# A change to a kernel

A Trainium2 kernel in Tile. Each change is traced through the code before it is run; then its result is given, and at the end why.

## The inputs

From the reference program:

~~~python
D_MODEL = 1024
BATCH = 1
SEQ = 1024
DEPTH = 2
GRID_W = 64
CTX_LEN = 256
BR_W = 512
D_A = BR_W
N_A = 64
H_A = D_A // N_A
R_DECAY = 64
R_ICLR = 64
GN_EPS = 64e-5
D_B = BR_W
CONV_K = 3
H_C = 4
DH_C = 64
DV_C = 2 * DH_C
D_QC = H_C * 2 * DH_C
D_C = H_C * DV_C
Q_BLOCK = 128
ROPE_BASE = 10000.0
N_BRANCH = 3
RMS_EPS = 1e-6
IN_WIDTHS = (D_A, D_A, D_A, R_DECAY, R_DECAY, R_ICLR, R_ICLR, D_A,
             D_B, D_B, D_B, D_B,
             D_QC, D_QC, D_C, D_C,
             N_BRANCH * D_MODEL)
N_IN = 4 * D_A + 2 * R_DECAY + 2 * R_ICLR + 4 * D_B + 2 * D_QC + 2 * D_C + N_BRANCH * D_MODEL
kernel_name = "hybrid_rwkv7_shortconv_diffattn_prefix_dit"
_drawn_inputs = setup_inputs
def setup_inputs(seed: int = 0) -> dict:
    key = jax.random.key(seed)
    ks = jax.random.split(key, 26)
    L, D = DEPTH, D_MODEL
    def nrm(k, shape, scale):
        return jax.random.normal(k, shape, jnp.float32) * scale
    return {
        "x": nrm(ks[0], (BATCH, SEQ, D), 1.0),
        "c": nrm(ks[1], (BATCH, D), 1.0),
        "ctx": nrm(ks[2], (BATCH, CTX_LEN, D), 1.0),
        "c_ctx": nrm(ks[3], (D,), 1.0),
        "w_mod": nrm(ks[4], (L, D, 3 * D), 0.5 * D ** -0.5),
        "b_mod": nrm(ks[5], (L, 3 * D), 0.02),
        "norm_g": 1.0 + nrm(ks[6], (L, D), 0.02),
        "w_in": nrm(ks[7], (L, D, N_IN), D ** -0.5),
        "decay_w0": jax.random.uniform(ks[8], (L, 2, D_A), jnp.float32, -5.0, 1.0),
        "decay_up": nrm(ks[9], (L, 2, R_DECAY, D_A), 0.1 * R_DECAY ** -0.5),
        "iclr_a0": nrm(ks[10], (L, 2, D_A), 0.5),
        "iclr_up": nrm(ks[11], (L, 2, R_ICLR, D_A), 0.1 * R_ICLR ** -0.5),
        "k_k": 0.85 + nrm(ks[12], (L, D_A), 0.05),
        "k_a": 1.0 + nrm(ks[13], (L, D_A), 0.05),
        "r_k": nrm(ks[14], (L, H_A, N_A), 0.1),
        "gn_g": 1.0 + nrm(ks[15], (L, D_A), 0.02),
        "gn_b": nrm(ks[16], (L, D_A), 0.02),
        "conv_w": nrm(ks[17], (L, CONV_K, D_B), CONV_K ** -0.5),
        "conv_b": nrm(ks[18], (L, D_B), 0.02),
        "qk_norm_g": 1.0 + nrm(ks[19], (L, 2, DH_C), 0.02),
        "lambda_qk": nrm(ks[20], (L, 4, DH_C), 0.1),
        "subln_g": 1.0 + nrm(ks[21], (L, DV_C), 0.02),
        "w_branch": nrm(ks[22], (L, N_BRANCH, BR_W, D), BR_W ** -0.5),
        "w_out": nrm(ks[23], (L, D, D), D ** -0.5),
    }
def setup_inputs(seed=0):
    import zlib
    import numpy as np
    out = dict(_drawn_inputs(seed))
    spreads = {}
    factors = {'norm_g': 4.55,
     'decay_up': 52.409,
     'iclr_up': 7.914,
     'k_k': 59.08,
     'k_a': 37.131,
     'gn_g': 64.0,
     'gn_b': 64.0,
     'conv_b': 43.564,
     'qk_norm_g': 26.201,
     'lambda_qk': 8.0,
     'subln_g': 64.0,
     'iclr_a0': 3.448}
    for name, (base, spread) in spreads.items():
        noise = np.random.default_rng([zlib.crc32(name.encode()), seed]).standard_normal(out[name].shape)
        drawn = base * np.exp(spread * noise) if base else spread * noise
        out[name] = __import__('jax').numpy.asarray(drawn.astype(out[name].dtype))
    for name, factor in factors.items():
        out[name] = (out[name] * factor).astype(out[name].dtype)
    return out
~~~

## The kernel

This version passes the check below. Parts that the changes do not touch are left out, as marked.

~~~python
import math
from contextlib import ExitStack
import concourse.bass as bass
import concourse.tile as tile
from concourse import mybir
from concourse._compat import with_exitstack
F32 = mybir.dt.float32
F32R = mybir.dt.float32r
I32 = mybir.dt.int32
AF = mybir.ActivationFunctionType
ALU = mybir.AluOpType
AX = mybir.AxisListType
PSUM = bass.MemoryType.PSUM
DRAM = bass.MemoryType.DRAM
NL = 2
T = 1280
TL = 1024
GROUPS = {True: [(0, 512), (512, 512), (1024, 256)], False: [(0, 512), (512, 512)]}
KAPPA = math.exp(-0.5)
FTH = 1
B_LW, B_KR, B_V, B_QD, B_KD, B_VD, B_UC, B_GZ, B_ZA, B_ZC, B_G = 0, 1, 5, 7, 9, 11, 13, 17, 21, 23, 25
V_W0, V_A0, V_KK, V_KA, V_RK, V_GG, V_GB, V_CW, V_CB, V_NG, V_BM, V_SG, NV = (
    0, 8, 16, 20, 24, 28, 32, 36, 48, 52, 60, 84, 85)
C_ID, C_BO, C_CM, C_MASK, C_ONE, C_SELB, C_SEL, C_E, C_J, NCONST = (
    0, 128, 256, 384, 512, 544, 672, 674, 930, 1058)
@with_exitstack
def tile_backbone(ctx: ExitStack, tc: tile.TileContext, xT_in, cond_in, w_mod, vecs, w_in, d_up, a_up,
                  qkg, lqk, w_br, w_out, consts, rope, out):
    nc = tc.nc
    te, ve, se, gp, dma = nc.tensor, nc.vector, nc.scalar, nc.gpsimd, nc.sync
    def pool(name, bufs=1, space=None, es=ctx):
        kw = {} if space is None else {"space": space}
        return es.enter_context(tc.tile_pool(name=name, bufs=bufs, **kw))
    const = pool("const")
    small = pool("small")
    big = pool("big")
    wp = pool("wp")
    dr = pool("dr", space=DRAM)
    pjs = [pool("pj", bufs=2, space=PSUM)]
    pjn = [0]
    def pj_tile():
        pjn[0] += 1
        return pjs[pjn[0] // 2 % len(pjs)].tile([128, 512], F32, tag="pj", name="pjt")
    cst = const.tile([128, NCONST], F32, name="cst")
    dma.dma_start(out=cst, in_=consts)
    ident = cst[:, C_ID:C_ID + 128]
    bones = cst[:, C_BO:C_BO + 128]
    cmat = cst[:, C_CM:C_CM + 128]
    mask = cst[:, C_MASK:C_MASK + 128]
    one32 = cst[:, C_ONE:C_ONE + 32]
    selb = cst[:, C_SELB:C_SELB + 128]
    jrev = cst[:, C_J:C_J + 128]
    sel2 = cst[:, C_SEL:C_SEL + 2]
    eye4 = cst[:, C_E:C_E + 256].rearrange("p (i m) -> p i m", m=8)
    eps = const.tile([128, 4], F32, name="eps")
    for i, v in enumerate((1e-6, 1e-12, 64e-5, 0.5)):
        ve.memset(eps[:, i:i + 1], v)
    rst = const.tile([128, 8, 64], F32, name="rst")
    ve.memset(rst, 1.0)
    ve.memset(rst[:, :, 0:1], 0.0)
    sc32 = const.tile([128, 8, 32], F32, name="sc32")
    ve.memset(sc32, 0.0)
    def dtile(shape, name):
        return dr.tile(shape, F32, name=name)
    x_dr = [xT_in] + [[dtile([128, T], f"x{l}_{k}") for k in range(8)] for l in range(1, NL)]
    kr_dr = [dtile([20, 128, 8, 128], f"kr{l}") for l in range(NL)]
    bk_dr = [dtile([20, 128, 8, 128], f"bk{l}") for l in range(NL)]
    v_dr = [[dtile([T, 512], f"v{l}_{d}") for d in range(2)] for l in range(NL)]
    bv_dr = [[dtile([128, T], f"bv{l}_{p}") for p in range(4)] for l in range(NL)]
    q_dr = [[dtile([128, T], f"q{l}_{h}") for h in range(4)] for l in range(NL)]
    k_dr = [[dtile([128, T], f"k{l}_{h}") for h in range(4)] for l in range(NL)]
# ... lines 72 to 77 left out
    o_dr = [[dtile([128, T], f"o{l}_{h}") for h in range(4)] for l in range(NL)]
    hTh = [None]
    hTl = [None]
    def big_pair(nm):
        hi = big.tile([128, 8, T], F32R, tag="bigh", name=nm + "h")
        lo = big.tile([128, 8, T], F32R, tag="bigl", name=nm + "l")
        return hi, lo
    def split(hi, lo, src):
        se.copy(out=hi, in_=src)
        ve.tensor_tensor(out=lo, in0=src, in1=hi, op=ALU.subtract)
    def wblock(src, nk=8):
        res = []
        for q in range(nk // 4):
            raw = wp.tile([128, 4, 256], F32, tag="wraw", name="wraw", bufs=2)
            dma.dma_start(out=raw, in_=src[:, 4 * q:4 * q + 4, :])
            hi = wp.tile([128, 4, 256], F32R, tag="whi", name="whi", bufs=3)
            lo = wp.tile([128, 4, 256], F32R, tag="wlo", name="wlo", bufs=3)
            split(hi, lo, raw)
            res.append((hi, lo))
        return res
    def mm3(ps, terms):
        n = 3 * len(terms)
        c = 0
        for (sh, sl), (mh, ml) in terms:
            for a, b in ((sh, mh), (sh, ml), (sl, mh)):
                te.matmul(out=ps, lhsT=a, rhs=b, start=(c == 0), stop=(c == n - 1))
                c += 1
    def cm_group(w, j, mov, t0, n):
        ps = pj_tile()
        terms = []
        for k in range(4 * len(w)):
            hi, lo = w[k // 4]
            s = slice(128 * j, 128 * j + 128)
            terms.append(((hi[:, k % 4, s], lo[:, k % 4, s]),
                          (mov[0][:, k, t0:t0 + n], mov[1][:, k, t0:t0 + n])))
        mm3(ps[:, :n], terms)
        return ps[:, :n]
    def cm_block(w, j, mov, groups, cb):
        for t0, n in groups:
            cb(cm_group(w, j, mov, t0, n), t0, n)
    def tm_block(w, pairs, cb):
        for i0 in pairs:
            ps = pj_tile().rearrange("p (e f) -> p e f", e=2)
            for e in range(2):
                t0 = (i0 + e) * 128
                terms = []
                for k in range(8):
                    hi, lo = w[k // 4]
                    terms.append(((hTh[0][:, k, t0:t0 + 128], hTl[0][:, k, t0:t0 + 128]),
                                  (hi[:, k % 4, :], lo[:, k % 4, :])))
                mm3(ps[:, e, :], terms)
            cb(ps, i0)
    def rsqrt_to(o, src, scale, ei, tmp):
        se.activation(out=tmp, in_=src, func=AF.Ln, scale=scale, bias=0.0 if ei is None else eps[:, ei:ei + 1])
        se.activation(out=o, in_=tmp, func=AF.Exp, scale=-0.5)
    def newton(rs, x, scale, tmp):
        ve.tensor_tensor(out=tmp, in0=rs, in1=rs, op=ALU.mult)
        ve.scalar_tensor_tensor(out=tmp, in0=x, scalar=-0.5 * scale, in1=tmp, op0=ALU.mult, op1=ALU.mult)
        ve.scalar_tensor_tensor(out=rs, in0=tmp, scalar=1.5, in1=rs, op0=ALU.add, op1=ALU.mult)
    def rsqrt_small(o, x, tmp):
        ve.tensor_scalar(out=tmp.bitcast(I32), in0=x.bitcast(I32), scalar1=1, scalar2=None, op0=ALU.logical_shift_right)
        ve.tensor_scalar(out=o.bitcast(I32), in0=tmp.bitcast(I32), scalar1=-1.0, scalar2=float(0x5f3759df),
                         op0=ALU.mult, op1=ALU.add)
        for _ in range(3):
            newton(o, x, 1.0, tmp)
    ones_t = const.tile([128, 128], F32, name="ones_t")
    ve.memset(ones_t, 1.0)
    cond = const.tile([128, 8, 2], F32, name="cond")
    cth = const.tile([128, 8, 2], F32, name="cth")
    dma.dma_start(out=cond, in_=cond_in)
    se.activation(out=cth, in_=cond, func=AF.Tanh, scale=0.5)
    ve.tensor_scalar(out=cth, in0=cth, scalar1=0.5, scalar2=0.5, op0=ALU.mult, op1=ALU.add)
    ve.tensor_tensor(out=sc32[:, :, 0:2], in0=cth, in1=cond, op=ALU.mult)
    vec, modT, G, up, hv = [], [], [], [], []
    for l in range(NL):
        vec.append(small.tile([128, NV], F32, name=f"vec{l}"))
        dma.dma_start(out=vec[l], in_=vecs[l])
        modT.append(small.tile([128, 24, 2], F32, name=f"modT{l}"))
        G.append(small.tile([128, 8, 2], F32, name=f"G{l}"))
        hv.append(small.tile([128, NV], F32, name=f"hv{l}"))
        ve.tensor_scalar(out=hv[l], in0=vec[l], scalar1=0.5, scalar2=None, op0=ALU.mult)
    def mod_stage(l, blocks):
        for b in blocks:
            ps = pj_tile()
            for q in range(2):
                raw = wp.tile([128, 4, 256], F32, tag="wraw", name="wraw", bufs=2)
                dma.dma_start(out=raw, in_=w_mod[l, b, :, 4 * q:4 * q + 4, :])
                for g in range(4):
                    te.matmul(out=ps[32 * g:32 * g + 32, 0:256], lhsT=sc32[:, 4 * q + g, :], rhs=raw[:, g, :],
                              start=(q == 0), stop=(q == 1), skip_group_check=True)
            mr = small.tile([128, 256], F32, tag="mr", name="mr", bufs=1)
            ve.tensor_copy(out=mr, in_=ps[:, 0:256])
            pm = pj_tile()
            for j in range(2):
                te.matmul(out=pm[:, 2 * j:2 * j + 2], lhsT=mr[:, 128 * j:128 * j + 128], rhs=sel2, start=True, stop=True)
            bm = vec[l][:, V_BM + 2 * b:V_BM + 2 * b + 2].unsqueeze(2).to_broadcast([128, 2, 2])
            m = modT[l][:, 2 * b:2 * b + 2, :]
            ve.tensor_tensor(out=m, in0=pm[:, 0:4].rearrange("p (j c) -> p j c", c=2), in1=bm, op=ALU.add)
            if 4 <= b < 8:
                ng = vec[l][:, V_NG + 2 * b - 8:V_NG + 2 * b - 6].unsqueeze(2).to_broadcast([128, 2, 2])
                ve.scalar_tensor_tensor(out=G[l][:, 2 * b - 8:2 * b - 6, :], in0=m, scalar=1.0, in1=ng, op0=ALU.add,
                                        op1=ALU.mult)
            elif b >= 8:
                ve.tensor_scalar(out=m, in0=m, scalar1=0.5, scalar2=None, op0=ALU.mult)
    def norm_stage(l, xt, xtok0, groups, sp, pps):
        for t0, n in groups:
            ci = 1 if t0 >= TL else 0
            ps = pps.tile([128, 512], F32, tag="st", name="st")
            for k in range(8):
                sq = sp.tile([128, 512], F32, tag="sq", name="sq", bufs=2)
                se.activation(out=sq[:, :n], in_=xt[k][:, t0:t0 + n], func=AF.Square)
                g = k % 4
                te.matmul(out=ps[32 * g:32 * g + 32, :n], lhsT=one32, rhs=sq[:, :n], start=(k < 4), stop=(k >= 4),
                          skip_group_check=True)
            st = sp.tile([128, 512], F32, tag="sts", name="sts", bufs=2)
            ve.tensor_copy(out=st[:, :n], in_=ps[:, :n])
            ps2 = pps.tile([128, 512], F32, tag="st", name="st")
            te.matmul(out=ps2[:, :n], lhsT=selb, rhs=st[:, :n], start=True, stop=True)
            rs = sp.tile([128, 512], F32, tag="rs", name="rs", bufs=2)
            ve.tensor_scalar(out=st[:, :n], in0=ps2[:, :n], scalar1=1.0 / 1024, scalar2=1e-6, op0=ALU.mult, op1=ALU.add)
            t = sp.tile([128, 512], F32, tag="ht", name="ht", bufs=3)
            rsqrt_to(rs[:, :n], st[:, :n], 1.0, None, t[:, :n])
            newton(rs[:, :n], st[:, :n], 1.0, t[:, :n])
            for k in range(8):
                t = sp.tile([128, 512], F32, tag="ht", name="ht", bufs=3)
                ve.scalar_tensor_tensor(out=t[:, :n], in0=xt[k][:, t0:t0 + n], scalar=G[l][:, k, ci:ci + 1],
                                        in1=rs[:, :n], op0=ALU.mult, op1=ALU.mult)
                sh = modT[l][:, k, ci:ci + 1]
                se.activation(out=hTh[0][:, k, t0:t0 + n], in_=t[:, :n], func=AF.Identity, bias=sh)
                ve.scalar_tensor_tensor(out=hTl[0][:, k, t0:t0 + n], in0=t[:, :n], scalar=sh,
                                        in1=hTh[0][:, k, t0:t0 + n], op0=ALU.add, op1=ALU.subtract)
    lam = [None]
    dd_all = [None]
    def proj_stage(l):
        full = l < NL - 1
        gall, gq = GROUPS[True], GROUPS[full]
        tall = list(range(0, 10, 2))
        tq = tall if full else list(range(0, 8, 2))
        hT = (hTh[0], hTl[0])
        es = ExitStack()
        p1 = pool("p1", es=es)
        ps = pool("p1s", bufs=2, space=PSUM, es=es)
        def t512(tag, bufs=2, n=512, dt=F32):
            return p1.tile([128, n], dt, tag=tag, name=tag, bufs=bufs)
        low = [[p1.tile([128, T], F32R, tag=f"low{i}{d}", name=f"low{i}{d}") for d in range(2)] for i in range(2)]
        w = wblock(w_in[l, B_LW])
        for i in range(2):
            def cb_low(p, t0, n):
                tl = t512("sq")
                se.activation(out=tl[:, :n], in_=p, func=AF.Copy if i else AF.Tanh)
                ll = t512("lol", dt=F32R, bufs=1)
                for d in range(2):
                    h = slice(64 * d, 64 * d + 64)
                    o = slice(64 - 64 * d, 128 - 64 * d)
                    se.copy(out=low[i][d][h, t0:t0 + n], in_=tl[h, :n])
                    ve.tensor_tensor(out=ll[h, :n], in0=tl[h, :n], in1=low[i][d][h, t0:t0 + n], op=ALU.subtract)
                    gp.dma_start(out=low[i][d][o, t0:t0 + n], in_=ll[h, :n])
            cm_block(w, i, hT, gall, cb_low)
        oka = p1.tile([128, 4], F32, tag="oka", name="oka")
        ve.tensor_scalar(out=oka, in0=hv[l][:, V_KA:V_KA + 4], scalar1=-1.0, scalar2=1.0, op0=ALU.mult, op1=ALU.add)
        def streams(pr, t0, n, uh, ul, ksb, kk, r):
            nc_ = n // 64
            for d in range(2):
                c0 = (1280 - t0 - n) // 64 if d else (0 if t0 >= TL else 4 + t0 // 64)
                rev = (lambda a: a[:, :n][:, ::-1]) if d else (lambda a: a[:, :n])
                c3 = lambda a: rev(a).rearrange("p (c t) -> p c t", t=64)
                f3 = lambda a: a[:, :n].rearrange("p (c t) -> p c t", t=64)
                tws = []
                for i, o in enumerate((V_W0, V_A0)):
                    pw = ps.tile([128, 512], F32, tag="pw", name="pw")
                    h = slice(64 * d, 64 * d + 64)
                    te.matmul(out=pw[:, :n], lhsT=uh[:, 2 * i + d, :], rhs=low[i][d][:, t0:t0 + n], start=True, stop=False)
                    te.matmul(out=pw[:, :n], lhsT=ul[h, 2 * i + d, :], rhs=low[i][d][h, t0:t0 + n], start=False, stop=True)
                    tw = t512(f"tw{i}", bufs=1)
                    c = o + 4 * d + pr
                    se.activation(out=tw[:, :n], in_=rev(pw), func=AF.Tanh, scale=0.5, bias=hv[l][:, c:c + 1])
                    tws.append(tw)
                tw, ta = tws
                se.activation(out=tw[:, :n], in_=tw[:, :n], func=AF.Identity, scale=0.5, bias=eps[:, 3:4])
                af = t512("af", bufs=1)
                se.activation(out=af[:, :n], in_=ta[:, :n], func=AF.Identity, scale=hv[l][:, V_KA + pr:V_KA + pr + 1],
                              bias=oka[:, pr:pr + 1])
                cs = t512("cs", bufs=1)
                ve.tensor_tensor_scan(out=cs[:, :n], data0=rst.rearrange("p c t -> p (c t)")[:, :n], data1=tw[:, :n],
                                      initial=0.0, op0=ALU.mult, op1=ALU.add)
                ce = p1.tile([128, 8, 65], F32, tag="ce", name="ce", bufs=1)
                gp.memset(ce[:, :, 0:1], 1.0)
                se.activation(out=ce[:, :nc_, 1:65], in_=f3(cs), func=AF.Exp, scale=-KAPPA)
                ic = t512("ic", bufs=1)
                se.activation(out=ic[:, :n], in_=cs[:, :n], func=AF.Exp, scale=KAPPA)
                gp.tensor_copy(out=dd_all[0][:, c0:c0 + nc_, 4 * d + pr], in_=ce[:, :nc_, 64])
                kr = p1.tile([128, 8, 2, 64], F32, tag="kr", name="kr", bufs=1)
                ve.scalar_tensor_tensor(out=kr[:, :nc_, 0, :], in0=c3(kk), scalar=-0.5, in1=ce[:, :nc_, 0:64],
                                        op0=ALU.mult, op1=ALU.mult)
                dst = kr_dr[l][c0:c0 + nc_, :, 4 * d + pr, :].rearrange("c p f -> p c f")
                if r is not None:
                    ve.tensor_tensor(out=kr[:, :nc_, 1, :], in0=c3(r), in1=ce[:, :nc_, 1:65], op=ALU.mult)
                    dma.dma_start(out=dst, in_=kr[:, :nc_].rearrange("p c s t -> p c (s t)"))
                else:
                    dma.dma_start(out=dst[:, :, 0:64], in_=kr[:, :nc_, 0, :])
                bk = p1.tile([128, 8, 2, 64], F32, tag="bkt", name="bkt", bufs=1)
# ... lines 279 to 288 left out
        for b in range(2):
            for pr in (2 * b, 2 * b + 1):
                w = wblock(w_in[l, B_KR + pr])
                uraw = p1.tile([128, 4, 128], F32, tag="uraw", name="uraw")
                for i, src in enumerate((d_up, a_up)):
                    for d in range(2):
                        for h in range(2):
                            dma.dma_start(out=uraw[64 * h:64 * h + 64, 2 * i + d, :],
                                          in_=src[l, 64 * d:64 * d + 64, 128 * pr:128 * pr + 128])
                uh = p1.tile([128, 4, 128], F32R, tag="uh", name="uh", bufs=1)
                ul = p1.tile([128, 4, 128], F32R, tag="ul", name="ul", bufs=1)
                split(uh, ul, uraw)
                bons[pr] = p1.tile([128, T], F32, tag="bon", name="bon", bufs=2)
                for t0, n in gall:
# ... lines 303 to 306 left out
                    sq = t512("sq")
                    se.activation(out=sq[:, :n], in_=p, func=AF.Square, scale=kkc)
                    pss = ps.tile([128, 512], F32, tag="st", name="st")
                    te.matmul(out=pss[:, :n], lhsT=bones, rhs=sq[:, :n], start=True, stop=True)
                    rs = t512("rs", bufs=1)
                    rsqrt_to(rs[:, :n], pss[:, :n], 1.0, 1, sq[:, :n])
                    kk = t512("kk")
                    ve.scalar_tensor_tensor(out=kk[:, :n], in0=ksb[:, :n], scalar=kkc, in1=rs[:, :n],
                                            op0=ALU.mult, op1=ALU.mult)
                    r = None
                    if full or t0 < TL:
                        p = cm_group(w, 1, hT, t0, n)
# ... lines 319 to 323 left out
                        pss = ps.tile([128, 512], F32, tag="st", name="st")
                        te.matmul(out=pss[:, :n], lhsT=bones, rhs=rk[:, :n], start=True, stop=True)
                        se.activation(out=bons[pr][:, t0:t0 + n], in_=pss[:, :n], func=AF.Copy, scale=0.5)
                    streams(pr, t0, n, uh, ul, ksb, kk, r)
            w = wblock(w_in[l, B_V + b])
            for j in range(2):
                pr = 2 * b + j
                def cb_v(p, t0, n):
# ... lines 332 to 337 left out
                    pt = ps.tile([128, 512], F32, tag="tr", name="tr")
                    for c in range(n // 128):
                        te.transpose(out=pt[:, 128 * c:128 * c + 128], in_=vcm[:, 128 * c:128 * c + 128], identity=ident)
                    src = pt
                    for d in range(2):
                        if d:
                            src = ps.tile([128, 512], F32, tag="tr", name="vrev")
                            te.matmul(out=src[:, :n], lhsT=jrev, rhs=vst[:, :n], start=True, stop=True)
                        vst = t512("vst")
                        se.copy(out=vst[:, :n], in_=src[:, :n])
                        for p_ in range(2):
                            dma.dma_start(out=v_dr[l][d][t0:t0 + n, 256 * p_ + 64 * pr:256 * p_ + 64 * pr + 64].rearrange(
# ... lines 350 to 358 left out
        gq_sb = p1.tile([128, 2, 2, 64], F32, tag="gq", name="gq")
        cs_t = p1.tile([128, 2, 10, 64], F32, tag="rope", name="ropet")
        tab = p1.tile([128, 2, 2, 10, 64], F32, tag="tab", name="tab")
# ... lines 362 to 367 left out
        for s, (blk, tl, dst) in enumerate(((B_QD, tq, q_dr[l]), (B_KD, tall, k_dr[l]))):
            for b in range(2):
                w = wblock(w_in[l, blk + b])
                def cb_qk(p, i0):
                    sq = t512("sq")
                    se.activation(out=sq, in_=p.rearrange("p e f -> p (e f)"), func=AF.Square)
                    ss = p1.tile([128, 8, 1], F32, tag="ss", name="ss", bufs=2)
                    ve.tensor_reduce(out=ss, in_=sq.rearrange("p (g d) -> p g d", d=64), axis=AX.X, op=ALU.add)
                    lr = p1.tile([128, 8, 1], F32, tag="lr", name="lr", bufs=2)
                    ve.tensor_scalar(out=ss, in0=ss, scalar1=1.0 / 64, scalar2=1e-6, op0=ALU.mult, op1=ALU.add)
                    rq = p1.tile([128, 8, 1], F32, tag="rq", name="rq", bufs=2)
# ... lines 379 to 393 left out
                    pt = ps.tile([128, 2, 2, 128], F32, tag="tr", name="tr")
# ... lines 395 to 398 left out
                    qt = p1.tile([128, 2, 256], F32, tag="qt", name="qt", bufs=2)
# ... lines 400 to 403 left out
        for b in range(2):
            w = wblock(w_in[l, B_VD + b])
            def cb_vd(p, i0):
                vt = p1.tile([128, 2, 256], F32, tag="qt", name="qt", bufs=2)
                se.copy(out=vt, in_=p)
                dma.dma_start(out=vd_dr[l][b][i0 * 128:i0 * 128 + 256, :].rearrange("(i p) f -> p i f", p=128),
                              in_=vt)
# ... lines 411 to 417 left out
        def off(t0):
            return t0 + 1 if t0 < TL else t0 + 3
        for pr in range(4):
            cu = p1.tile([128, T + 4], F32, tag="cu", name="cu", bufs=2)
            cv = p1.tile([128, T], F32, tag="cv", name="cv", bufs=2)
# ... lines 423 to 432 left out
            for t0, n in gq:
                o = off(t0)
                d = cv[:, t0:t0 + n]
                se.activation(out=d, in_=cu[:, o:o + n], func=AF.Identity, scale=cw[1], bias=cb)
                ve.scalar_tensor_tensor(out=d, in0=cu[:, o - 1:o - 1 + n], scalar=cw[0], in1=d, op0=ALU.mult, op1=ALU.add)
                ve.scalar_tensor_tensor(out=d, in0=cu[:, o + 1:o + 1 + n], scalar=cw[2], in1=d, op0=ALU.mult, op1=ALU.add)
            w = wblock(w_in[l, B_GZ + pr])
            for t0, n in gq:
# ... lines 441 to 443 left out
                th = t512("th")
                se.activation(out=th[:, :n], in_=p, func=AF.Tanh, scale=0.5)
                ve.scalar_tensor_tensor(out=th[:, :n], in0=th[:, :n], scalar=1.0, in1=p, op0=ALU.add, op1=ALU.mult)
                ve.tensor_tensor(out=d, in0=th[:, :n], in1=d, op=ALU.mult)
                dma.dma_start(out=y_dr[l][pr][:, t0:t0 + n], in_=d)
        es.close()
    def rwkv_stage(l):
# ... lines 451 to 457 left out
        def prep(c):
            y = full or c >= 4
            ny = 128 if y else 64
            kr = rp.tile([128, 8, 128], F32, tag="kr", name="kr", bufs=3)
            bkT = rp.tile([128, 8, 128], F32, tag="bkT", name="bkT", bufs=1)
            uv = rp.tile([128, 2, 2, 4, 64], F32, tag="uv", name="uv", bufs=2)
            dma.dma_start(out=bkT, in_=bk_dr[l][c])
            dma.dma_start(out=kr[:, :, 0:ny], in_=kr_dr[l][c, :, :, 0:ny])
            fw = 1024 + 64 * c if c < 4 else 64 * c - 256
            bw = 128 * ((1216 - 64 * c) // 128) + 64 * (c % 2)
            for d, row in enumerate((fw, bw)):
# ... lines 469 to 471 left out
            mb = rp.tile([128, 2, 2, 4, 128], F32, tag="mb", name="mb", bufs=3)
            mk = mask[:, 0:ny].unsqueeze(1).to_broadcast([128, 4, ny])
            for d in range(2):
                for p in range(2):
                    pa = pre.tile([128, 4, 128], F32, tag="pre", name="pa")
                    s = slice(64 * p, 64 * p + 64)
                    for pr in range(4):
                        te.matmul(out=pa[:, pr, 0:ny], lhsT=bkT[s, 4 * d + pr, :], rhs=kr[s, 4 * d + pr, 0:ny],
                                  start=True, stop=True)
                    ve.tensor_tensor(out=mb[:, d, p, :, 0:ny], in0=pa[:, :, 0:ny], in1=mk, op=ALU.mult)
            dg = rp.tile([128, 2, 4, 32], F32, tag="dg", name="dg", bufs=1)
# ... lines 483 to 486 left out
            bk = rp.tile([128, 2, 4, 128], F32, tag="bk", name="bk", bufs=2)
            for d in range(2):
                pt = pre.tile([128, 4, 128], F32, tag="pre", name="pt")
# ... lines 490 to 492 left out
            atf = rp.tile([128, 8, 132], F32, tag="at", name="at", bufs=1)
# ... lines 494 to 498 left out
            R = rp.tile([128, 32, 8], F32, tag="R", name="R", bufs=1)
            P = rp.tile([128, 4 * 7 * 28], F32, tag="P", name="P", bufs=1)
            t4 = rp.tile([128, 8, 4, 4], F32, tag="t4", name="t4", bufs=1)
# ... lines 502 to 504 left out
            def view(a, b, c):
                return P[:, 0:a * b * c].rearrange("p (a b c) -> p a b c", b=b, c=c)
            for i in (2, 1, 0):
                n = 4 - i
# ... lines 509 to 527 left out
            tt = rp.tile([128, 8, 32], F32, tag="tt", name="tt", bufs=3)
            ve.transpose(out=tt.rearrange("p u (m x) -> p m u x", x=4), in_=R.rearrange("p i m -> p m i"))
            return y, kr, mb, bk, uv, tt
        def chain(c, st, S, yst):
            y, kr, mb, bk, uv, tt = st
            half = [slice(64 * p, 64 * p + 64) for p in range(2)]
            X = chn.tile([128, 2, 4, 64], F32, tag="X", name="X")
            for d, pr, p in units:
                te.matmul(out=X[half[1 - p], d, pr, :], lhsT=mb[half[p], d, p, pr, 0:64], rhs=uv[half[p], d, p, pr, :],
                          start=(d == 0 and pr == 0), stop=False, skip_group_check=True)
            for d, pr, p in units:
                te.matmul(out=X[half[1 - p], d, pr, :], lhsT=kr[half[p], 4 * d + pr, 0:64], rhs=S[half[p], d, pr, :],
                          start=False, stop=False, skip_group_check=True)
            U = chn.tile([128, 2, 4, 64], F32, tag="U", name="U")
            for q in range(2):
                x1 = rp.tile([128, 2, 4, 64], F32, tag="xs", name="xs", bufs=2)
                se.copy(out=x1, in_=X)
                for d, pr, p in units:
                    b0 = 64 * (1 - p)
                    s = slice(b0 + 32 * q, b0 + 32 * q + 32)
                    te.matmul(out=U[s, d, pr, :], lhsT=tt[s, 4 * d + pr, :], rhs=x1[s, d, pr, :], start=True,
                              stop=True, skip_group_check=True)
                for p, cp in ((0, ve.tensor_copy), (1, se.copy)):
                    b0 = 64 * (1 - p)
                    s = slice(b0 + 32 * q, b0 + 32 * q + 32)
                    cp(out=uv[s, :, p], in_=U[s])
                if q == 0:
                    for d, pr, p in units:
                        b0 = 64 * (1 - p)
                        s = slice(b0, b0 + 32)
                        te.matmul(out=X[b0 + 32:b0 + 64, d, pr, :], lhsT=mb[s, d, p, pr, 32:64],
                                  rhs=uv[s, d, p, pr, :], start=False, stop=True, skip_group_check=True)
            D = chn.tile([128, 2, 4, 64], F32, tag="D", name="D")
            for d, pr, p in units:
                te.matmul(out=D[half[p], d, pr, :], lhsT=bk[:, d, pr, half[p]], rhs=uv[:, d, p, pr, :],
                          start=True, stop=True, skip_group_check=True)
            Sn = rp.tile([128, 2, 4, 64], F32, tag="S", name="S", bufs=2)
            ve.tensor_tensor(out=Sn, in0=D, in1=S, op=ALU.add)
            ve.tensor_tensor(out=f8(Sn), in0=f8(Sn), in1=dd_all[0][:, c, :].unsqueeze(2).to_broadcast([128, 8, 64]),
                             op=ALU.mult)
            if y:
                Y = chn.tile([128, 2, 4, 64], F32, tag="Y", name="Y")
                for d, pr, p in units:
                    te.matmul(out=Y[half[p], d, pr, :], lhsT=S[half[p], d, pr, :], rhs=kr[half[p], 4 * d + pr, 64:128],
                              start=(d == 0 and pr == 0), stop=False, skip_group_check=True)
                    te.matmul(out=Y[half[p], d, pr, :], lhsT=uv[:, d, p, pr, :], rhs=mb[:, d, p, pr, 64:128],
                              start=False, stop=True, skip_group_check=True)
                i = c % 2
                se.copy(out=yst[:, 0, :, 64 * i:64 * i + 64], in_=Y[:, 0])
                se.copy(out=yst[:, 1, :, 64 - 64 * i:128 - 64 * i][:, :, ::-1], in_=Y[:, 1])
                if i:
                    w = c // 2
                    for d, tb in enumerate((1024 + 128 * w if w < 2 else 128 * w - 256, 1152 - 128 * w)):
                        dma.dma_start(out=yd_dr[l][d][:, :, tb:tb + 128], in_=yst[:, d])
            return Sn
        S = rp.tile([128, 2, 4, 64], F32, tag="S", name="S", bufs=2)
        ve.memset(S, 0.0)
        sts = [prep(0), prep(1)]
        for c in range(20):
            if c % 2 == 0:
                yst = rp.tile([128, 2, 4, 128], F32, tag="yst", name="yst", bufs=1)
            S = chain(c, sts.pop(0), S, yst)
# ... lines 590 to 592 left out
    def z_stage(l, sp):
        gq = GROUPS[l < NL - 1]
        for blk, dst in ((B_ZA, za_dr[l]), (B_ZC, zc_dr[l])):
            for b in range(2):
                w = wblock(w_in[l, blk + b])
                for j in range(2):
                    def cb_z(p, t0, n):
                        th = sp.tile([128, 512], F32, tag="fth", name="fth", bufs=FTH)
                        se.activation(out=th[:, :n], in_=p, func=AF.Tanh, scale=0.5)
                        ve.scalar_tensor_tensor(out=th[:, :n], in0=th[:, :n], scalar=1.0, in1=p, op0=ALU.add,
                                                op1=ALU.mult)
                        dma.dma_start(out=dst[2 * b + j][:, t0:t0 + n], in_=th[:, :n])
                    cm_block(w, j, (hTh[0], hTl[0]), gq, cb_z)
    def g_stage(l, sp):
        gq = GROUPS[l < NL - 1]
        for i in range(3):
            for b in range(4):
                w = wblock(w_in[l, B_G + 4 * i + b])
                for j in range(2):
                    def cb_g(p, t0, n):
                        th = sp.tile([128, 512], F32, tag="fth", name="fth", bufs=FTH)
                        se.activation(out=th[:, :n], in_=p, func=AF.Tanh, scale=0.5)
                        dma.dma_start(out=th_dr[l][i][2 * b + j][:, t0:t0 + n], in_=th[:, :n])
                    cm_block(w, j, (hTh[0], hTl[0]), gq, cb_g)
    def attn_stage(l):
# ... lines 618 to 623 left out
        lq = ap.tile([128, 4, 64], F32, tag="lq", name="lq")
        lm = ap.tile([128, 4], F32, tag="lm", name="lm")
        dma.dma_start(out=lq, in_=lqk[l].partition_broadcast(128))
        for i in range(2):
            ve.tensor_tensor(out=lq[:, 2 * i], in0=lq[:, 2 * i], in1=lq[:, 2 * i + 1], op=ALU.mult)
            ve.tensor_reduce(out=lm[:, i:i + 1], in_=lq[:, 2 * i], axis=AX.X, op=ALU.add)
        se.activation(out=lm[:, 0:2], in_=lm[:, 0:2], func=AF.Exp)
        ve.tensor_tensor(out=lm[:, 2:3], in0=lm[:, 1:2], in1=lm[:, 0:1], op=ALU.subtract)
        ve.tensor_scalar(out=lm[:, 3:4], in0=lm[:, 2:3], scalar1=-lam_init, scalar2=None, op0=ALU.add)
        nlam = lm[:, 3:4]
        for h in range(4):
            kd = []
            for c in range(2):
                raw = ap.tile([128, T], F32, tag="araw", name="araw", bufs=1)
                for e in range(2):
                    dma.dma_start(out=raw[64 * e:64 * e + 64, :], in_=k_dr[l][h][64 * c:64 * c + 64, :])
                kh = ap.tile([128, T], F32R, tag=f"kh{c}", name="kh")
                kl = ap.tile([128, T], F32R, tag=f"kl{c}", name="kl")
                split(kh, kl, raw)
                kd.append((kh, kl))
            vh = ap.tile([128, 10, 128], F32R, tag="vh", name="vh")
            vl = ap.tile([128, 10, 128], F32R, tag="vl", name="vl")
            raw = ap.tile([128, 10, 128], F32, tag="araw", name="araw", bufs=1)
# ... lines 647 to 649 left out
            for qb in range(5 if full else 4):
                q0 = 256 * qb
                key0 = TL if q0 >= TL else 0
                nk = T - key0
                chunks = [(c, min(512, T - c)) for c in range(key0, T, 512)]
                nkt = nk // 128
                qraw = ap.tile([128, 2, 256], F32, tag="qraw", name="qraw", bufs=2)
# ... lines 657 to 659 left out
                qs = ap.tile([128, 2, 256], F32R, tag="qs", name="qs", bufs=2)
                se.copy(out=qs, in_=qraw)
                ve.tensor_tensor(out=qs[64:128], in0=qraw[64:128], in1=qs[64:128], op=ALU.subtract)
                ath = ap.tile([128, 10, 256], F32R, tag="ath", name="ath", bufs=1)
                atl = ap.tile([128, 10, 256], F32R, tag="atl", name="atl", bufs=1)
                for e in range(2):
                    ex, sm = [], []
                    for c in range(2):
                        mx = ap.tile([128, 4], F32, tag="mx", name="mx", bufs=4)
                        tiles = []
                        for x0, (c0, n) in enumerate(chunks):
                            s = pss.tile([128, 512], F32, tag="s", name="s")
# ... lines 672 to 677 left out
                        if nch > 1:
                            ve.tensor_reduce(out=mx[:, 0:1], in_=mx[:, 0:nch], axis=AX.X, op=ALU.max)
                        ve.tensor_scalar(out=mx[:, 3:4], in0=mx[:, 0:1], scalar1=-0.125, scalar2=None, op0=ALU.mult)
                        p = ap.tile([128, T], F32, tag=f"p{c}", name="p", bufs=2 - c)
                        sums = ap.tile([128, 4], F32, tag="sums", name="sums", bufs=4)
                        for x0, (c0, n) in enumerate(chunks):
                            o = c0 - key0
                            se.activation(out=p[:, o:o + n], in_=tiles[x0][:, :n], func=AF.Exp, scale=0.125,
                                          bias=mx[:, 3:4], accum_out=sums[:, x0:x0 + 1])
                        if nch > 1:
                            ve.tensor_reduce(out=sums[:, 0:1], in_=sums[:, 0:nch], axis=AX.X, op=ALU.add)
# ... lines 689 to 691 left out
                    ve.tensor_tensor(out=sm[1][:, 1:2], in0=sm[1][:, 1:2], in1=nlam, op=ALU.mult)
                    se.activation(out=ex[1][:, :nk], in_=ex[1][:, :nk], func=AF.Copy, scale=sm[1][:, 1:2])
                    ve.scalar_tensor_tensor(out=ex[0][:, :nk], in0=ex[0][:, :nk], scalar=sm[0][:, 1:2], in1=ex[1][:, :nk],
                                            op0=ALU.mult, op1=ALU.add)
                    for k0 in range(0, nkt, 4):
                        m = min(4, nkt - k0)
                        pt = pst.tile([128, 4, 128], F32, tag="at", name="at")
# ... lines 699 to 704 left out
                po = pst.tile([128, 256], F32, tag="at", name="o")
                mm3(po, [((vh[:, kt0 + k, :], vl[:, kt0 + k, :]), (ath[:, k, :], atl[:, k, :])) for k in range(nkt)])
                y = ap.tile([128, 256], F32, tag="oy", name="oy", bufs=2)
# ... lines 708 to 710 left out
    def load_set():
        se.preload_act_table_set("natural_log_exp_and_others")
    def branch_stage(l, mh, ml):
# ... lines 714 to 720 left out
        sgc = bp.tile([128, 1], F32, tag="sgc", name="sgc")
        ve.tensor_scalar(out=sgc, in0=hv[l][:, V_SG:V_SG + 1], scalar1=1.0 - lam_init, scalar2=None, op0=ALU.mult)
        def y_a(pr, t0, n):
            a, b, bv, za = (bp.tile([128, 512], F32, tag=t, name=t, bufs=2) for t in ("ra", "rb", "rbv", "rza"))
            for t, src in ((a, yd_dr[l][0][:, pr]), (b, yd_dr[l][1][:, pr]), (bv, bv_dr[l][pr]), (za, za_dr[l][pr])):
                dma.dma_start(out=t[:, :n], in_=src[:, t0:t0 + n])
            ve.tensor_tensor(out=a[:, :n], in0=a[:, :n], in1=b[:, :n], op=ALU.add)
            pc = pps.tile([128, 512], F32, tag="pc", name="pc")
            te.matmul(out=pc[:, :n], lhsT=cmat, rhs=a[:, :n], start=True, stop=True)
            se.activation(out=b[:, :n], in_=pc[:, :n], func=AF.Square)
            pv = pps.tile([128, 512], F32, tag="st", name="st")
            te.matmul(out=pv[:, :n], lhsT=bones, rhs=b[:, :n], start=True, stop=True)
            rsqrt_to(b[:, :n], pv[:, :n], 1.0 / 64, 2, a[:, :n])
            ve.scalar_tensor_tensor(out=a[:, :n], in0=pc[:, :n], scalar=hv[l][:, V_GG + pr:V_GG + pr + 1],
# ... lines 735 to 737 left out
            ve.tensor_tensor(out=a[:, :n], in0=a[:, :n], in1=za[:, :n], op=ALU.mult)
            return a
        def y_b(pr, t0, n):
            a = bp.tile([128, 512], F32, tag="ra", name="ra", bufs=2)
            dma.dma_start(out=a[:, :n], in_=y_dr[l][pr][:, t0:t0 + n])
            return a
        def y_c(h, t0, n):
            a, b, zc = (bp.tile([128, 512], F32, tag=t, name=t, bufs=2) for t in ("ra", "rb", "rza"))
            dma.dma_start(out=a[:, :n], in_=o_dr[l][h][:, t0:t0 + n])
            dma.dma_start(out=zc[:, :n], in_=zc_dr[l][h][:, t0:t0 + n])
            se.activation(out=b[:, :n], in_=a[:, :n], func=AF.Square)
            pv = pps.tile([128, 512], F32, tag="st", name="st")
            te.matmul(out=pv[:, :n], lhsT=ones_t, rhs=b[:, :n], start=True, stop=True)
            ln = bp.tile([128, 512], F32, tag="rbv", name="ln", bufs=2)
            rsqrt_to(b[:, :n], pv[:, :n], 1.0 / 128, 0, ln[:, :n])
            ve.scalar_tensor_tensor(out=a[:, :n], in0=a[:, :n], scalar=sgc, in1=b[:, :n], op0=ALU.mult, op1=ALU.mult)
            ve.tensor_tensor(out=a[:, :n], in0=a[:, :n], in1=zc[:, :n], op=ALU.mult)
            return a
        ysrc = (y_a, y_b, y_c)
        parts = [(0, 640), (640, 640)] if full else [(0, 512), (512, 512)]
        for p0, pn in parts:
            sub = [(c, pn // 2) for c in (0, pn // 2)] if full else [(0, pn)]
            acc = bp.tile([128, 8, 640], F32, tag="acc", name="acc", bufs=1)
            for n_, i in enumerate((1, 0, 2)):
                yh = bp.tile([128, 4, 640], F32R, tag="yh", name="yh", bufs=2)
                yl = bp.tile([128, 4, 640], F32R, tag="yl", name="yl", bufs=2)
# ... lines 764 to 766 left out
                for b in range(4):
                    w = wblock(w_br[l, i, b], nk=4)
                    for j in range(2):
                        db = 2 * b + j
                        th = bp.tile([128, 640], F32, tag="th", name="th", bufs=2)
                        dma.dma_start(out=th[:, :pn], in_=th_dr[l][i][db][:, p0:p0 + pn])
                        def cb(p, t0, n):
                            tn = th[:, t0:t0 + n]
                            if n_ == 0:
                                ve.scalar_tensor_tensor(out=acc[:, db, t0:t0 + n], in0=tn, scalar=1.0, in1=p,
                                                        op0=ALU.add, op1=ALU.mult)
                                return
                            ve.scalar_tensor_tensor(out=tn, in0=tn, scalar=1.0, in1=p, op0=ALU.add, op1=ALU.mult)
                            ve.tensor_tensor(out=acc[:, db, t0:t0 + n], in0=tn, in1=acc[:, db, t0:t0 + n], op=ALU.add)
                            if n_ == 2:
                                o = slice(p0 + t0, p0 + t0 + n)
                                split(mh[:, db, o], ml[:, db, o], acc[:, db, t0:t0 + n])
                        cm_block(w, j, (yh, yl), sub, cb)
        es.close()
    def out_stage(l, mh, ml, xn):
# ... lines 787 to 789 left out
        for b in range(4):
            w = wblock(w_out[l, b])
            for j in range(2):
                db = 2 * b + j
                xr = op.tile([128, T], F32, tag="xr", name="xr", bufs=2)
                nt = T if full else TL
                dma.dma_start(out=xr[:, :nt], in_=x_dr[l][db][:, :nt])
                def cb(p, t0, n):
                    ci = 1 if t0 >= TL else 0
                    g = modT[l][:, 16 + db, ci:ci + 1]
                    if full:
                        o = xn[:, db, t0:t0 + n]
                        ve.scalar_tensor_tensor(out=o, in0=p, scalar=g, in1=xr[:, t0:t0 + n], op0=ALU.mult, op1=ALU.add)
                        dma.dma_start(out=x_dr[l + 1][db][:, t0:t0 + n], in_=o)
                    else:
                        o = xr[:, t0:t0 + n]
                        ve.scalar_tensor_tensor(out=o, in0=p, scalar=g, in1=o, op0=ALU.mult, op1=ALU.add)
                        dma.dma_start(out=out[db, :, t0:t0 + n], in_=o)
# ... lines 808 to 812 left out
    xt = xp.tile([128, 8, T], F32, tag="x", name="x0")
# ... lines 814 to 816 left out
    hTh[0], hTl[0] = big_pair("hT0")
    norm_stage(0, [xt[:, k, :] for k in range(8)], 0, GROUPS[True], xp, pps)
    es0.close()
    for l in range(NL):
        lt = ExitStack()
        lp = pool(f"lp{l}", es=lt)
        dd_all[0] = lp.tile([128, 20, 8], F32, tag="dd", name="dd")
# ... lines 824 to 835 left out
        if l < NL - 1:
            es2 = ExitStack()
            xp = pool(f"xp{l + 1}", es=es2)
            xn = xp.tile([128, 8, T], F32, tag="x", name=f"x{l + 1}")
            out_stage(l, mh, ml, xn)
            pps = pool(f"np{l + 1}", bufs=2, space=PSUM, es=es2)
            hTh[0], hTl[0] = big_pair(f"hT{l + 1}")
            norm_stage(l + 1, [xn[:, k, :] for k in range(8)], 0, GROUPS[True], xp, pps)
            es2.close()
        else:
            out_stage(l, mh, ml, None)
_UNITS = ([12, 13] + [u for p in range(4) for u in (4 + p, p)] + list(range(8, 12)) + list(range(34, 46))
          + [u for p in range(4) for u in (26 + p, 22 + p)] + [u for p in range(4) for u in (18 + p, 30 + p)]
          + list(range(14, 18)) + list(range(46, 74)))
def _layout(inputs):
# ... lines 851 to 871 left out
    c[r, C_J + 127 - r] = 1
    bo = (r[:, None] // 64 == r[None, :] // 64).astype(f)
    c[:, C_BO:C_BO + 128] = bo
    c[:, C_CM:C_CM + 128] = np.eye(128, dtype=f) - bo / 64
    t = np.arange(64)
    c[:, C_MASK:C_MASK + 64] = (r[:, None] % 64 < t[None, :])
    c[:, C_MASK + 64:C_MASK + 128] = (r[:, None] % 64 <= t[None, :])
    c[:, C_ONE:C_ONE + 32] = 1
    c[::32, C_SELB:C_SELB + 128] = 1
    c[::32, C_SEL] = 1
    c[1::32, C_SEL + 1] = 1
    e = (np.arange(32)[None, :, None] == 4 * np.arange(8)[None, None, :] + (r % 4)[:, None, None])
    c[:, C_E:C_E + 256] = e.reshape(128, 256)
    a["consts"] = c
    rows = TL // 64
    row = np.repeat(np.arange(rows), 64).astype(f)
    col = np.tile(np.arange(64), rows).astype(f)
    inv = (f(10000.0) ** (-np.arange(16, dtype=f) / f(16))).astype(f)
    ang = np.concatenate([row[:, None] * inv, col[:, None] * inv], axis=-1).reshape(TL, 2, 1, 16)
    cos = np.ones((T, 2, 2, 16), f)
    sin = np.zeros((T, 2, 2, 16), f)
# ... lines 893 to 896 left out
    a["rope"] = tabs.transpose(2, 0, 1, 3)
    return {k: np.ascontiguousarray(v) for k, v in a.items()}
_INS = ["xT", "cond", "w_mod", "vecs", "w_in", "d_up", "a_up", "qkg", "lqk", "w_br", "w_out", "consts", "rope"]
def kernel(**inputs):
# ... lines 901 to 908 left out
    for name in _INS:
        a = laid[name]
        arrays[f"in_{name}_dram"] = a
        args.append(nc.dram_tensor(f"in_{name}_dram", a.shape, _mybir.dt.from_np(a.dtype), kind="ExternalInput").ap())
    args.append(nc.dram_tensor("out_0_dram", (8, 128, TL), F32, kind="ExternalOutput").ap())
# ... lines 914 to 916 left out
    o = _np.asarray(r.results[0]["out_0_dram"])
    return _np.ascontiguousarray(o.reshape(1024, TL).T).reshape(1, TL, 1024)
~~~

## The check

Each version is built for the chip and then run in the instruction-level simulator with its race detector on. The run must end, and the outputs must be finite and agree with the reference within bounds. A version can fail by a data race, a semaphore race, a deadlock, NaN or inf, wrong values, a read of memory that it has not written, or a refusal by the build. The simulator fills memory that was never written with NaN and refuses most reads of bytes that still belong to an earlier tile. Tile gives a tile its slot at its first write; tiles of one tag take their slots in the order in which the code first writes them, while other ready work may be reordered; a deadlock over slots is found when the kernel is built.

## Change 1, to the kernel above

~~~diff
--- before.py
+++ after.py
@@ -18,6 +18,7 @@
 GROUPS = {True: [(0, 512), (512, 512), (1024, 256)], False: [(0, 512), (512, 512)]}
 KAPPA = math.exp(-0.5)
 FTH = 1
+LS = True
 B_LW, B_KR, B_V, B_QD, B_KD, B_VD, B_UC, B_GZ, B_ZA, B_ZC, B_G = 0, 1, 5, 7, 9, 11, 13, 17, 21, 23, 25
 V_W0, V_A0, V_KK, V_KA, V_RK, V_GG, V_GB, V_CW, V_CB, V_NG, V_BM, V_SG, NV = (
     0, 8, 16, 20, 24, 28, 32, 36, 48, 52, 60, 84, 85)
@@ -128,6 +129,12 @@
                 mm3(ps[:, e, :], terms)
             cb(ps, i0)
     def rsqrt_to(o, src, scale, ei, tmp):
+        if LS:
+            with tc.tile_critical():
+                se.preload_act_table_set("natural_log_exp_and_others")
+                se.activation(out=tmp, in_=src, func=AF.Ln, scale=scale, bias=0.0 if ei is None else eps[:, ei:ei + 1])
+                se.activation(out=o, in_=tmp, func=AF.Exp, scale=-0.5)
+            return
         se.activation(out=tmp, in_=src, func=AF.Ln, scale=scale, bias=0.0 if ei is None else eps[:, ei:ei + 1])
         se.activation(out=o, in_=tmp, func=AF.Exp, scale=-0.5)
     def newton(rs, x, scale, tmp):
~~~

### Trace

1. Hunks in order. First: `LS = True`, a module constant, no buffer. Second: at the head of `rsqrt_to`, `if LS:` opens `tc.tile_critical()`, issues `se.preload_act_table_set("natural_log_exp_and_others")`, then the same `Ln` into `tmp` and `Exp` from `tmp` into `o`, and returns. The two old lines become unreachable. No pool tag, shape, index or PSUM bank changes.

2. Name `LS`: is it bound to something else? Printed module names include `FTH`, `NL` and `KAPPA`, none of them `LS`. The local `sl` name differs. `tc` is the parameter of `tile_backbone`, in scope for the nested `rsqrt_to`. That closes it.

3. Callers, with numbers. `norm_stage`, first trip t0=0, n=512: `rsqrt_to(rs[:, :n], st[:, :n], 1.0, None, t[:, :n])`; here `t` is a fresh "ht" tile and `rs` a fresh one, both first written inside the section. Middle trip t0=512, n=512; last trip t0=1024, n=256. `proj_stage` gives `rsqrt_to(rs[:, :n], pss[:, :n], 1.0, 1, sq[:, :n])`, per pair and group, `tmp` being `sq`. `y_a` uses `a` as `tmp` and `pv` as source; `y_c` uses `ln`. Whether `cb_qk` calls it is in left-out lines.

4. Operand legality: `Ln` reads SBUF `st` or PSUM `pss`/`pv` on ScalarE, fp32, with bias 0.0 or `eps[:, ei:ei + 1]`, written at the start by `ve.memset(eps[:, i:i + 1], v)`. `Exp` reads SBUF and writes SBUF. All were legal operands in the old lines with identical shapes.

5. Is the table set right? The Trainium skill's ScalarE page says `natural_log_exp_and_others` holds both exp and ln, so both functions are found in one loaded set. `load_set` already calls the same builder method with the same string. A later `Tanh` from another set would need its own load, which that page says a back-end pass places before each activation needing one. Values computed are unchanged.

6. Can a slot deadlock arise from the first writes inside the section? In `norm_stage`, "ht" has bufs=3 and "rs" bufs=2. For the group at t0=512, the "ht" slot wanted is released by `se.activation(out=hTh[0]...)` and the `hTl` subtraction of an earlier k, none of which needs the section. For t0=1024, `rs` takes the slot of the first group, whose readers all precede. In `proj_stage`, "rs" has bufs=1 and its only reader is the `kk` multiply of the earlier group. No cycle follows from the printed lines.

7. Order at the section's edges: `Ln` needs `st` from VectorE or `pss` from TensorE; `newton` or the `kk` multiply needs `o`. These cross the boundary of the section, which is one unit to the scheduler, and its inputs and outputs remain tracked tile accesses. Nothing printed breaks them.

8. Order inside the section: what makes `Exp` wait for `Ln`? `Ln` writes `tmp[:, :512]`, and the very next ScalarE instruction, `se.activation(out=o, in_=tmp, func=AF.Exp, scale=-0.5)`, reads the same 512 columns. Before the change both were ordinary Tile instructions and the read-after-write got a semaphore. `tile_critical` is the construct for custom synchronization: its contents are atomic for scheduling, and the waits among them are the author's. The new lines hold no `.then_inc` and no `wait_ge`.

9. Could queue order close it? ScalarE is a strict FIFO, but that gives issue order. The Trainium skill's VectorE page warns that a same-engine read-after-write without a semaphore is read stale: the tail of a tile just written, and likewise a ScalarE accumulator output used by the next op. It also says back-to-back ACTIVATEs overlap by about 93 ns on the ScalarE page. The preload stands before `Ln`, not between the two, so it separates nothing. The suspicion therefore stands, at the first group of `norm_stage` for layer 0.

10. Weighing. The write of `t[:, :512]` by `Ln` and its read by `Exp` are left unordered by any semaphore on every schedule, from the first call on. A race detector meets this before any value check. The residual doubt is whether the builder still adds a same-engine wait within a critical section, since its treatment there is not shown. Forecast: a data race on `tmp` between the two ScalarE instructions.

Verdict before the run: it fails with a data race (chance of passing: 32 in 100).

### Result

The version failed with a data race.

~~~text
RaceCondition: Single-core race (core 0)
READ(ht_436) without proper synchronization with prior op WRITE(ht_436) which is Activation instruction #12, but this READ is only synchronized with Activation instructions through #11.
Prior Instruction I-440 : ACT Activation out=[dt.float32@ht_436_set:[[512, 128], [1, 512]]] in=[dt.float32@sts_430_set:[[512, 128], [1, 512]], 0, 1, 0] func=ActivationFunctionType.Ln 
Current Instruction I-441 : ACT Activation out=[dt.float32@rs_434_set:[[512, 128], [1, 512]]] in=[dt.float32@ht_436_set:[[512, 128], [1, 512]], 0, -0.5, 0] func=ActivationFunctionType.Exp 
~~~

## Trying a fix

Steps 8 to 10 found this fault. The message's prior I-440 is the Ln, Activation instruction #12, writing ht_436; current I-441 is the Exp reading it, synchronized only through #11. A repair must order that pair. Moving Exp outside the section restores Tile's tracked dependency for every printed caller.

~~~diff
--- before.py
+++ after.py
@@ -134,5 +134,5 @@
                 se.preload_act_table_set("natural_log_exp_and_others")
                 se.activation(out=tmp, in_=src, func=AF.Ln, scale=scale, bias=0.0 if ei is None else eps[:, ei:ei + 1])
-                se.activation(out=o, in_=tmp, func=AF.Exp, scale=-0.5)
+            se.activation(out=o, in_=tmp, func=AF.Exp, scale=-0.5)
             return
         se.activation(out=tmp, in_=src, func=AF.Ln, scale=scale, bias=0.0 if ei is None else eps[:, ei:ei + 1])
~~~

The section keeps the preload beside the Ln, and its write of tmp is tracked at its edge, so the Exp outside should wait for it as in the passing kernel. No tile, slot or bank count changes. Another activation may now come between Ln and Exp; if it changes the table set to one without Exp, Exp needs its own load. The remaining doubt is whether the section's completion covers the Ln write for a reader on the same engine. Chance of passing: 80 in 100.

The patched version passed the check.

The run confirms that, with the `Exp` outside the section, Tile orders its read of `tmp`, and that no second fault appeared; the patched version was not run on a chip. The patch cures the fault. It gives up the part of the change that kept `Ln` and `Exp` in one unit: another activation may now come between them. It sits in `rsqrt_to`, so it serves every caller.

## Why change 1 failed

The rule that decides the case comes from the message, read with the code: inside `tc.tile_critical()` this consecutive dependent pair on one engine got no wait from Tile, and the new lines supply none. In the unchanged `rsqrt_to` both were ordinary Tile instructions, ordered by Tile's own dependency tracking.

On a chip, the ScalarE queue is FIFO and the Trainium skill's ScalarE page says back-to-back ACTIVATEs overlap by about 93 ns. Its VectorE page measures stale reads for unsynchronized VectorE pairs, and for a ScalarE accumulator output used as `scale`. An ordinary ACTIVATE stream read is not among the measured cases, so harm on a chip is plausible but not run.

The trace in hindsight. The forecast was right. Step 8 decided it. The result confirms step 9's place, `norm_stage`, and settles step 10's doubt whether the builder adds a same-engine wait there: for this pair it did not.

Step 6 agrees with the printed lines: in `proj_stage` the `kk` multiply is the only printed reader of "rs". Neither the failing run nor that of the patched version reported a deadlock. It has no bearing on the race.

Step 3 left open whether `cb_qk` calls `rsqrt_to`, because those lines are left out; the race did not depend on it.

To carry over. When instructions are moved into `tc.tile_critical()`, look for a producer and consumer that both lie inside, even on one engine such as ScalarE, and check that an explicit wait or an explicit drain orders them or that one of the two stays outside.
